# ScalarE takes over the first convolution tap of the FFN up-projection, and the adaLN piece schedule of layer 0's FFN phases is redistributed

A Trainium2 kernel in raw Bass, reviewed for correctness before it was run.

## The reference

~~~python
import jax
import jax.numpy as jnp
from jax import lax
import numpy as np
D_MODEL = 2048
BATCH = 1
SEQ = 256
DEPTH = 2
CHUNK = 64
Q_BLOCK = 128
EPS = 1e-6
M_HEADS = 4
M_DQK = 128
M_DV = 256
F_HEADS = 8
F_DH = 128
G_HEADS = 4
G_DK = 256
G_DV = 512
G_RANK = 16
G_TAU = 16.0
D_FF = 5632
CONV_W = 3
N_EVEN = (DEPTH + 1) // 2
N_ODD = DEPTH // 2
EVEN_SIZES = (M_HEADS * M_DQK, M_HEADS * M_DQK, M_HEADS * M_DV, M_HEADS * M_DV, 2 * M_HEADS,
              F_HEADS * F_DH, F_HEADS * F_DH, F_HEADS * F_DH, F_HEADS)
EVEN_IN = sum(EVEN_SIZES)
EVEN_OUT = M_HEADS * M_DV + F_HEADS * F_DH
ODD_SIZES = (G_HEADS * G_DK, G_HEADS * G_DK, G_HEADS * G_DV, G_HEADS * G_DV, G_RANK)
ODD_IN = sum(ODD_SIZES)
ODD_OUT = G_HEADS * G_DV
kernel_name = "hybrid_mlstm_fox_gla_convffn_block"
def _split(u, sizes):
    return jnp.split(u, np.cumsum(sizes)[:-1].tolist(), axis=-1)
def rms_norm(x, w):
    xf = x.astype(jnp.float32)
    y = xf * lax.rsqrt(jnp.mean(xf * xf, axis=-1, keepdims=True) + EPS)
    return (y * w.astype(jnp.float32)).astype(x.dtype)
def _to_chunks(a):
    b, t, h = a.shape[:3]
    a = a.reshape((b, t // CHUNK, CHUNK, h) + a.shape[3:])
    return jnp.moveaxis(a, (1, 3), (0, 2))
def _from_chunks(a):
    a = jnp.moveaxis(a, (0, 2), (1, 3))
    b, nc, l, h = a.shape[:4]
    return a.reshape((b, nc * l, h) + a.shape[4:])
def mlstm(q, k, v, i_pre, f_pre):
    b, t, h, dk = q.shape
    dv = v.shape[-1]
    f32 = jnp.float32
    qc = _to_chunks(q.astype(f32) * dk ** -0.5)
    kc = _to_chunks(k.astype(f32))
    vc = _to_chunks(v.astype(f32))
    lfc = _to_chunks(jax.nn.log_sigmoid(f_pre.astype(f32)))
    igc = _to_chunks(i_pre.astype(f32))
    causal = jnp.tril(jnp.ones((CHUNK, CHUNK), dtype=bool))
    def step(carry, inp):
        c_st, n_st, m_st = carry
        qb, kb, vb, lf, ig = inp
        cum = jnp.cumsum(lf, axis=-1)
        dmat = cum[..., :, None] - cum[..., None, :] + ig[..., None, :]
        dmat = jnp.where(causal, dmat, -jnp.inf)
        inter = cum + m_st[..., None]
        m_t = jnp.maximum(inter, jnp.max(dmat, axis=-1))
        s = jnp.einsum("bhtd,bhsd->bhts", qb, kb) * jnp.exp(dmat - m_t[..., None])
        g = jnp.exp(inter - m_t)
        num = (jnp.einsum("bhts,bhsv->bhtv", s, vb)
               + g[..., None] * jnp.einsum("bhtd,bhdv->bhtv", qb, c_st))
        den = jnp.sum(s, axis=-1) + g * jnp.einsum("bhtd,bhd->bht", qb, n_st)
        h_out = num / jnp.maximum(jnp.abs(den), jnp.exp(-m_t))[..., None]
        last = cum[..., -1]
        dec = last[..., None] - cum + ig
        m_new = jnp.maximum(last + m_st, jnp.max(dec, axis=-1))
        ws = jnp.exp(dec - m_new[..., None])
        gs = jnp.exp(last + m_st - m_new)
        c_new = gs[..., None, None] * c_st + jnp.einsum("bhs,bhsd,bhsv->bhdv", ws, kb, vb)
        n_new = gs[..., None] * n_st + jnp.einsum("bhs,bhsd->bhd", ws, kb)
        return (c_new, n_new, m_new), h_out
    init = (jnp.zeros((b, h, dk, dv), f32), jnp.zeros((b, h, dk), f32), jnp.zeros((b, h), f32))
    _, hs = lax.scan(step, init, (qc, kc, vc, lfc, igc))
    return _from_chunks(hs)
def forgetting_attention(q, k, v, f_pre):
    b, t, h, d = q.shape
    cum = jnp.cumsum(jax.nn.log_sigmoid(f_pre.astype(jnp.float32)), axis=1).transpose(0, 2, 1)
    nb = t // Q_BLOCK
    q_blocks = q.reshape(b, nb, Q_BLOCK, h, d).transpose(1, 0, 2, 3, 4)
    cum_blocks = cum.reshape(b, h, nb, Q_BLOCK).transpose(2, 0, 1, 3)
    starts = jnp.arange(nb, dtype=jnp.int32) * Q_BLOCK
    key_pos = jnp.arange(t, dtype=jnp.int32)
    scale = d ** -0.5
    def one_block(args):
        qi, cum_i, start = args
        logits = jnp.einsum("bqhd,bkhd->bhqk", qi, k, preferred_element_type=jnp.float32) * scale
        logits = logits + (cum_i[..., :, None] - cum[..., None, :])
        q_pos = start + jnp.arange(Q_BLOCK, dtype=jnp.int32)
        logits = jnp.where(q_pos[:, None] >= key_pos[None, :], logits, -jnp.inf)
        p = jax.nn.softmax(logits, axis=-1)
        return jnp.einsum("bhqk,bkhd->bqhd", p.astype(v.dtype), v)
    out = lax.map(one_block, (q_blocks, cum_blocks, starts))
    return out.transpose(1, 0, 2, 3, 4).reshape(b, t, h, d)
def gla(q, k, v, log_a):
    b, t, h, dk = q.shape
    dv = v.shape[-1]
    f32 = jnp.float32
    qc = _to_chunks(q.astype(f32) * dk ** -0.5)
    kc = _to_chunks(k.astype(f32))
    vc = _to_chunks(v.astype(f32))
    lac = _to_chunks(log_a.astype(f32))
    causal = jnp.tril(jnp.ones((CHUNK, CHUNK), dtype=bool))[:, :, None]
    def step(s_st, inp):
        qb, kb, vb, la = inp
        cum = jnp.cumsum(la, axis=2)
        diff = cum[:, :, :, None, :] - cum[:, :, None, :, :]
        decay = jnp.exp(jnp.where(causal, diff, -jnp.inf))
        attn = jnp.einsum("bhtd,bhsd,bhtsd->bhts", qb, kb, decay)
        o = (jnp.einsum("bhts,bhsv->bhtv", attn, vb)
             + jnp.einsum("bhtd,bhdv->bhtv", qb * jnp.exp(cum), s_st))
        last = cum[:, :, -1:, :]
        s_new = (jnp.exp(last[:, :, 0, :])[..., None] * s_st
                 + jnp.einsum("bhsd,bhsv->bhdv", kb * jnp.exp(last - cum), vb))
        return s_new, o
    _, os_ = lax.scan(step, jnp.zeros((b, h, dk, dv), f32), (qc, kc, vc, lac))
    return _from_chunks(os_)
def even_mixer(h, w_in, m_gate_b, m_norm_w, fox_f_b, w_out):
    b, t, _ = h.shape
    u = h @ w_in
    mq, mk, mv, mo, mg, fq, fk, fv, ff = _split(u, EVEN_SIZES)
    mg = mg + m_gate_b
    hm = mlstm(mq.reshape(b, t, M_HEADS, M_DQK), mk.reshape(b, t, M_HEADS, M_DQK),
               mv.reshape(b, t, M_HEADS, M_DV), mg[..., :M_HEADS], mg[..., M_HEADS:])
    hm = rms_norm(hm.astype(h.dtype), m_norm_w.reshape(M_HEADS, M_DV))
    hm = hm * jax.nn.sigmoid(mo).reshape(b, t, M_HEADS, M_DV)
    hf = forgetting_attention(fq.reshape(b, t, F_HEADS, F_DH), fk.reshape(b, t, F_HEADS, F_DH),
                              fv.reshape(b, t, F_HEADS, F_DH), ff + fox_f_b)
    y = jnp.concatenate([hm.reshape(b, t, -1), hf.reshape(b, t, -1)], axis=-1)
    return y @ w_out
def odd_mixer(h, w_in, a_w2, a_b, g_norm_w, w_out):
    b, t, _ = h.shape
    u = h @ w_in
    gq, gk, gv, gr, ga = _split(u, ODD_SIZES)
    log_a = jax.nn.log_sigmoid((ga @ a_w2 + a_b).astype(jnp.float32)) / G_TAU
    o = gla(gq.reshape(b, t, G_HEADS, G_DK), gk.reshape(b, t, G_HEADS, G_DK),
            gv.reshape(b, t, G_HEADS, G_DV), log_a.reshape(b, t, G_HEADS, G_DK))
    o = rms_norm(o.astype(h.dtype), g_norm_w.reshape(G_HEADS, G_DV))
    o = o * jax.nn.silu(gr).reshape(b, t, G_HEADS, G_DV)
    return o.reshape(b, t, -1) @ w_out
def conv_ffn(h, w_in, conv_w, conv_b, w_out):
    u = h @ w_in
    u = lax.conv_general_dilated(u, conv_w, window_strides=(1,), padding=((CONV_W - 1, 0),),
                                 dimension_numbers=("NWC", "WIO", "NWC"),
                                 feature_group_count=2 * D_FF) + conv_b
    a, g = jnp.split(u, 2, axis=-1)
    return (a * jax.nn.gelu(g, approximate=True)) @ w_out
def setup_inputs(seed: int = 0) -> dict:
    key = jax.random.key(seed)
    ks = jax.random.split(key, 24)
    nrm = jax.random.normal
    d = D_MODEL
    x = nrm(ks[0], (BATCH, SEQ, d), jnp.float32)
    c = nrm(ks[1], (BATCH, d), jnp.float32)
    ada_w = nrm(ks[2], (DEPTH, d, 6 * d), jnp.float32) * (0.5 * d ** -0.5)
    ada_b = 0.02 * nrm(ks[3], (DEPTH, 6 * d), jnp.float32)
    norm_w = 1.0 + 0.05 * nrm(ks[4], (DEPTH, 4, d), jnp.float32)
    even_in_w = nrm(ks[5], (N_EVEN, d, EVEN_IN), jnp.float32) * d ** -0.5
    i_b = 0.1 * nrm(ks[6], (N_EVEN, M_HEADS), jnp.float32)
    f_b = jnp.linspace(3.0, 6.0, M_HEADS)[None, :] + 0.1 * nrm(ks[7], (N_EVEN, M_HEADS), jnp.float32)
    m_gate_b = jnp.concatenate([i_b, f_b], axis=-1)
    m_norm_w = 1.0 + 0.05 * nrm(ks[8], (N_EVEN, M_HEADS * M_DV), jnp.float32)
    fox_f_b = jnp.linspace(1.0, 4.0, F_HEADS)[None, :] + 0.1 * nrm(ks[9], (N_EVEN, F_HEADS), jnp.float32)
    even_out_w = nrm(ks[10], (N_EVEN, EVEN_OUT, d), jnp.float32) * EVEN_OUT ** -0.5
    odd_in_w = nrm(ks[11], (N_ODD, d, ODD_IN), jnp.float32) * d ** -0.5
    gla_a_w2 = nrm(ks[12], (N_ODD, G_RANK, G_HEADS * G_DK), jnp.float32) * G_RANK ** -0.5
    gla_a_b = 0.1 * nrm(ks[13], (N_ODD, G_HEADS * G_DK), jnp.float32)
    gla_norm_w = 1.0 + 0.05 * nrm(ks[14], (N_ODD, G_HEADS * G_DV), jnp.float32)
    odd_out_w = nrm(ks[15], (N_ODD, ODD_OUT, d), jnp.float32) * ODD_OUT ** -0.5
    ffn_in_w = nrm(ks[16], (DEPTH, d, 2 * D_FF), jnp.float32) * d ** -0.5
    ffn_conv_w = nrm(ks[17], (DEPTH, CONV_W, 1, 2 * D_FF), jnp.float32) * CONV_W ** -0.5
    ffn_conv_b = 0.02 * nrm(ks[18], (DEPTH, 2 * D_FF), jnp.float32)
    ffn_out_w = nrm(ks[19], (DEPTH, D_FF, d), jnp.float32) * D_FF ** -0.5
    return {"x": x, "c": c, "ada_w": ada_w, "ada_b": ada_b, "norm_w": norm_w,
            "even_in_w": even_in_w, "m_gate_b": m_gate_b, "m_norm_w": m_norm_w,
            "fox_f_b": fox_f_b, "even_out_w": even_out_w, "odd_in_w": odd_in_w,
            "gla_a_w2": gla_a_w2, "gla_a_b": gla_a_b, "gla_norm_w": gla_norm_w,
            "odd_out_w": odd_out_w, "ffn_in_w": ffn_in_w, "ffn_conv_w": ffn_conv_w,
            "ffn_conv_b": ffn_conv_b, "ffn_out_w": ffn_out_w}
def reference(x, c, ada_w, ada_b, norm_w, even_in_w, m_gate_b, m_norm_w, fox_f_b, even_out_w,
              odd_in_w, gla_a_w2, gla_a_b, gla_norm_w, odd_out_w, ffn_in_w, ffn_conv_w,
              ffn_conv_b, ffn_out_w):
    cond = jax.nn.silu(c)
    for layer in range(DEPTH):
        mod = (cond @ ada_w[layer] + ada_b[layer])[:, None, :]
        sh_m, sc_m, g_m, sh_f, sc_f, g_f = jnp.split(mod, 6, axis=-1)
        h = rms_norm(x, norm_w[layer, 0]) * (1.0 + sc_m) + sh_m
        j = layer // 2
        if layer % 2 == 0:
            y = even_mixer(h, even_in_w[j], m_gate_b[j], m_norm_w[j], fox_f_b[j], even_out_w[j])
        else:
            y = odd_mixer(h, odd_in_w[j], gla_a_w2[j], gla_a_b[j], gla_norm_w[j], odd_out_w[j])
        x = x + g_m * rms_norm(y, norm_w[layer, 1])
        h = rms_norm(x, norm_w[layer, 2]) * (1.0 + sc_f) + sh_f
        y = conv_ffn(h, ffn_in_w[layer], ffn_conv_w[layer], ffn_conv_b[layer], ffn_out_w[layer])
        x = x + g_f * rms_norm(y, norm_w[layer, 3])
    return x
_drawn_inputs = setup_inputs
def setup_inputs(seed=0):
    import zlib
    import numpy as np
    out = dict(_drawn_inputs(seed))
    spreads = {}
    factors = {'m_norm_w': 4.709, 'gla_a_b': 3.974, 'gla_norm_w': 3.87, 'ffn_conv_b': 3.638}
    for name, (base, spread) in spreads.items():
        noise = np.random.default_rng([zlib.crc32(name.encode()), seed]).standard_normal(out[name].shape)
        drawn = base * np.exp(spread * noise) if base else spread * noise
        out[name] = jnp.asarray(drawn.astype(out[name].dtype))
    for name, factor in factors.items():
        out[name] = (out[name] * factor).astype(out[name].dtype)
    return out
~~~

## The kernel before

This version passed the check below.

Parts that the change does not touch are left out, as marked.

~~~python
from contextlib import ExitStack
import numpy as np
import concourse.bass as bass
from concourse import mybir
F32 = mybir.dt.float32
F32R = mybir.dt.float32r
U8 = mybir.dt.uint8
ALU = mybir.AluOpType
ACT = mybir.ActivationFunctionType
AX_X = mybir.AxisListType.X
P = 128
T = 256
TB = T // P
D = 2048
DK = D // P
EPS = 1e-6
LAYERS = 2
M_HEADS, M_DQK, M_DV = 4, 128, 256
F_HEADS, F_DH = 8, 128
G_HEADS, G_DK, G_DV, G_RANK, G_TAU = 4, 256, 512, 16, 16.0
D_FF = 5632
CONV_W = 3
GATES = 16
UNIT = DK * P
RAW_SLOTS, SPLIT_SLOTS = 4, 2
PIECE = 1024
PIECES = D // P * (D // PIECE)
SECTIONS = 6 * LAYERS
ADA_SLOTS, EARLY_SLOTS = 2, 4
HEAD_SLOTS = 8
HEAD_USES = DK // RAW_SLOTS
FF_GROUPS = (16, 16, 12)
LEVELS = 8
NEG = -1e30
class Phase:
    def __init__(self, kind, layer, bodies, units, ada, group=0, dest=0, side=None, side0=0):
        self.kind, self.layer, self.bodies, self.units, self.ada = kind, layer, bodies, units, ada
        self.group, self.dest, self.side, self.side0 = group, dest, side, side0
# ... lines 39 to 44 left out
        self.peel = self.head = 0
    def place(self, n, t, a, pairs):
        self.n0, self.t0, self.a0, self.pairs = n, t, a, pairs
        self.end = n + self.bodies * self.units
        self.a_end = a + self.bodies * self.per_body
        self.closes = self.per_body > 0 and self.a_end % PIECES == 0
        pairs += 2 * self.bodies if self.kind == "ff_up" else 0
        return self.end, t + self.bodies * self.tiles, self.a_end, pairs
    def token_unit(self, j):
        if self.kind == "mixed" and j < 8:
            return j % 2, tail(self)[0][j // 2], j < 2, j >= 6
        tile, g = divmod(j, self.k_units)
        return tile, g, g == 0, g == self.k_units - 1
    def straight(self, i):
        first = self.a0 + i * self.per_body
        return (i < self.head or i >= self.bodies - self.peel
                or any(a % PIECES in (0, PIECES - 1) for a in range(first, first + self.per_body)))
MQ, MK, MO, FQ, FK = 0, 4, 8, 16, 24
GQ, GK, GR = 0, 8, 16
def plan():
    no, down = (0,) * 4, (1, 2, 2, 1) * 4
    phases = [Phase("gates", 0, 1, 1, (0,)),
              Phase("values", 0, 1, 8, (2,) * 8, dest=M_HEADS * M_DV),
              Phase("columns", 0, 2, 4, (3,) * 4, dest=MQ, side="fox"),
              Phase("values", 0, 1, 8, (3, 2) * 4, side="fox", side0=2),
              Phase("columns", 0, 2, 4, (2,) * 4, dest=MO, side="mlstm"),
              Phase("mixed", 0, 1, 16, (0, 0, 0, 1, 1, 2, 2, 2, 2, 2, 2, 2, 2, 2, 0, 0)),
              Phase("ff_up", 0, 8, 4, (1,) * 4, 0), Phase("ff_down", 0, 1, 16, down, 0),
              Phase("ff_up", 0, 8, 4, (1,) * 4, 1), Phase("ff_down", 0, 1, 16, down, 1),
              Phase("ff_up", 0, 6, 4, (1,) * 4, 2),
              Phase("ff_down", 0, 1, 12, (1, 2, 2, 1, 2, 2, 1, 2, 2, 1, 0, 0), 2),
              Phase("gates", 1, 1, 1, (0,)),
              Phase("columns", 1, 4, 4, (2, 1, 2, 1), dest=GQ, side="decay"),
              Phase("values", 1, 2, 8, (0,) * 8, side="gla"),
              Phase("columns", 1, 2, 8, (0,) * 8, dest=GR, side="gla", side0=2),
              Phase("mixed", 1, 1, 16, (0, 0, 0, 0, 1, 1, 1, 2, 2, 2, 2, 2, 2, 1, 0, 0)),
              Phase("ff_up", 1, 8, 4, no, 0), Phase("ff_down", 1, 1, 16, (1,) * 16, 0),
              Phase("ff_up", 1, 8, 4, no, 1), Phase("ff_down", 1, 1, 16, (1,) * 16, 1),
              Phase("ff_up", 1, 6, 4, no, 2), Phase("ff_down", 1, 1, 12, no * 3, 2)]
    state = (0, 0, 2 * PIECES, 0)
    for ph in phases:
        state = ph.place(*state)
        starts_gla = ph.side == "gla" and ph.side0 == 0
# ... lines 88 to 95 left out
PHASES, UNITS = plan()
X_PIECES = ((0, 0, 1024), (0, 1024, 1024), (1, 0, 1024), (1, 1024, 512), (1, 1536, 512))
S_Y, S_X = 16, 24
S_R, S_RHO, S_EPS, S_WARM = 64, 66, 68, 69
CHUNKS = D // 512
PAUSE = next(ph for ph in PHASES if ph.side == "gla").a0
EARLY_END = next(ph for ph in PHASES if ph.side == "mlstm").a0
assert (EARLY_END - 2 * PIECES) % EARLY_SLOTS == 0
def piece_slot(ph, k):
    a = ph.a0 - 2 * PIECES + k
    if ph.a0 < EARLY_END:
# ... lines 107 to 110 left out
V_ADAB = 0
V_NORM = V_ADAB + SECTIONS * DK
V_MNORM = V_NORM + LAYERS * 4 * DK
V_GNORM = V_MNORM + M_HEADS * M_DV // P
V_AB = V_GNORM + G_HEADS * G_DV // P
V_GATEB = V_AB + G_HEADS * G_DK // P
V_COEF = V_GATEB + 1
V_CONV = V_COEF + M_HEADS + F_HEADS
FF_TILES = 2 * D_FF // P
V_END = V_CONV + LAYERS * FF_TILES * (CONV_W + 1)
V_AT = 32 * T
REGION = V_AT + TB * D
OWN = {("ff_up", None): 8, ("columns", "fox"): 6, ("values", "fox"): 12, ("columns", "mlstm"): 14,
       ("values", "gla"): 8, ("columns", "gla"): 8}
class Tally:
    def __init__(self, sem, start=0):
        self.sem, self.base, self.at, self.extra = sem, start, start, 0
    def tick(self, k=1):
        self.at = self.at + k
        self.extra += k
        return k
    def step(self, k=1):
        self.tick(k)
        return self.at
    def enter(self, i, per):
# ... lines 136 to 156 left out
def program(nc, w_dram, head_dram, ada_dram, c_dram, vec_dram, x_dram, ident_dram, causal_dram, blocks_dram, w2_dram, row_dram,
            out_dram):
    with ExitStack() as ctx:
        def sb(name, shape, dt=F32):
            return ctx.enter_context(nc.sbuf_tensor(name, shape, dt))
        def sem(name):
            return ctx.enter_context(nc.semaphore(name))
# ... lines 164 to 235 left out
        bank = [ctx.enter_context(nc.psum_tensor(f"bank{k}", [P, 512], F32)) for k in range(8)]
# ... lines 237 to 269 left out
        s_na = sem("normed_by_scalar")
        s_nv = sem("normed_by_vector")
        s_hh = sem("act_hi_ready")
        s_act = sem("act_ready")
        s_row_out = sem("gamma_row_stored")
        s_row = sem("gamma_row_ready")
        s_gamma = sem("gamma_ready")
        s_gt = sem("gamma_transposed")
        s_rows = sem("gamma_rows_ready")
        s_alpha = sem("alpha_ready")
        s_x = sem("x_updated")
        s_gelu = sem("gelu_ready")
        s_mul = sem("ff_product_ready")
        s_mh = sem("mid_hi_ready")
        s_mid = sem("mid_ready")
        s_store = sem("stored")
        names = ("masks_ready", "gate_abs_exp", "gate_log_ready", "gate_rows_ready",
                 "gate_transposed", "gate_columns_ready", "fox_queries_staged", "fox_values_staged",
                 "fox_row_ready", "fox_scores_ready", "fox_max_ready", "fox_exp_ready", "fox_weights_ready",
                 "fox_transposed", "fox_weights_staged", "fox_attended", "fox_stored",
                 "mlstm_queries_staged", "mlstm_values_staged", "mlstm_row_ready", "mlstm_scores_ready",
                 "mlstm_max_ready", "mlstm_exp_ready", "mlstm_weights_ready", "mlstm_transposed",
                 "mlstm_weights_staged", "mlstm_attended", "mlstm_squares_ready", "mlstm_squares_summed",
                 "mlstm_stored", "loaded_a_w2", "gla_values_staged", "gla_gate_projected",
                 "gla_gate_log_steps", "gla_decays_ready", "gla_head_staged", "gla_level_exponents",
# ... lines 295 to 299 left out
        block = ctx.enter_context(nc.Block())
        def unit(ph, i, j):
            return ph.n0 + i * ph.units + j
        def fox_pair(ph, i, j):
            return ph.side0 + (i if ph.units == 4 else j // 4), j % 4
        @block.sync
        def _(sp):
# ... lines 307 to 312 left out
            def load_piece(a, slot):
                src = ada_dram[bass.ds(a, 1)].rearrange("a p n -> p (a n)")
                sp.dma_start(pieces[slot], src).then_inc(s_piece[slot], 16)
            for kt in range(DK):
                for k in range(4):
# ... lines 318 to 322 left out
                if kt == 0:
                    sp.dma_start(vec[:, :], vec_dram).then_inc(s_in["vec"], 16)
                if kt >= RAW_SLOTS:
                    sp.wait_ge(s_slab, kt - RAW_SLOTS + 1)
# ... lines 327 to 339 left out
            for ph in PHASES:
                def body(i, ph=ph):
                    k = 0
                    for j in range(ph.units):
# ... lines 344 to 346 left out
                            load_unit(n + RAW_SLOTS + 1, (ph.n0 + j + 1) % RAW_SLOTS)
                        if ph.a0 == PAUSE and ph.kind == "mixed" and j == 3:
                            sp.wait_ge(s["gla_stored"], G_HEADS)
                            for more in range(ADA_SLOTS):
                                load_piece(PAUSE + more, more)
                        for _ in range(ph.ada[j]):
                            a = ph.a0 + i * ph.per_body + k
                            if ph.a0 < EARLY_END:
                                ahead = EARLY_SLOTS
                                slot = piece_slot(ph, k)[0]
                                wanted = not isinstance(a, int) or a + ahead < EARLY_END + ADA_SLOTS
                            else:
                                ahead, slot = ADA_SLOTS, k % ADA_SLOTS
                                wanted = not isinstance(a, int) or not (a + ahead >= SECTIONS * PIECES
                                                                        or PAUSE <= a + ahead < PAUSE + ADA_SLOTS)
                            if wanted:
                                sp.wait_ge(s_mac, a + 1)
                                load_piece(a + ahead, slot)
                            k += 1
                if ph.kind == "gates" and ph.layer == 1:
                    sp.wait_ge(s["mlstm_stored"], 2 + M_HEADS)
                    sp.dma_start(g_w2, w2_dram).then_inc(s["loaded_a_w2"], 16)
                straight = ph.per_body > 0 and ph.a_end in (PAUSE, SECTIONS * PIECES)
                kept, ph.peel = ph.peel, max(ph.peel, int(straight))
                repeat(sp, ph, body)
# ... lines 372 to 377 left out
        def _(sc):
            def split(n, slot, raw_slot, uses):
                sc.wait_ge(s_raw[raw_slot], 16 * uses)
                sc.wait_ge(s_unit, n + 1)
                sc.activation(hi[:, slot, :], raw[:, raw_slot, :], ACT.Copy).then_inc(s_hi, 1)
            def split_next(ph, i, j):
# ... lines 384 to 388 left out
            means = Tally(s_mean)
            def root(at_, scale=1.0, bias=0.0):
                sc.wait_ge(s_mean, means.step())
                sc.activation(at_, at_, ACT.Sqrt, bias=bias, scale=scale).then_inc(s_root, 1)
            def token_root(at, size):
                root(stat[:, at:at + size], 1.0 / D, stat[:, S_EPS:S_EPS + 1])
# ... lines 395 to 432 left out
            def square_y(ph, chunk):
                m = 2 * ph.layer + int(ph.kind == "ff_down")
                for tb in range(TB):
                    if tb == 0:
                        sc.wait_ge(s_yt, CHUNKS * m + chunk + 1)
                    else:
                        sc.wait_ge(s_evac, 2 + ph.t0 + chunk + 1)
                    col = S_Y + CHUNKS * tb + chunk
                    done = TB * (CHUNKS * m + chunk) + tb
# ... lines 442 to 455 left out
            def gate_ln():
                sc.wait_ge(s_evac, 2 + 1)
                sc.activation(gate_t1, gates[:, :], ACT.Abs).then_inc(s["gate_abs_exp"], 1)
                sc.wait_ge(s["gate_abs_exp"], 1)
                sc.activation(gate_t1, gate_t1, ACT.Exp, scale=-1.0).then_inc(s["gate_abs_exp"], 1)
                sc.wait_ge(s["gate_abs_exp"], 2)
                sc.activation(gate_t1, gate_t1, ACT.Ln, bias=1.0).then_inc(s["gate_log_ready"], 1)
            def u_tile(k):
                return region[:, bass.ds(k * T, T)]
            def column(c):
                return stat[:, c:c + 1]
            def before_split(ph, i, j):
                if ph.side == "fox":
                    pair, r = fox_pair(ph, i, j)
                    if r == 0:
                        sc.wait_ge(s_hea, 4)
                        sc.wait_ge(s["gate_columns_ready"], 1)
                        for k in range(2):
                            sc.activation(fox_q(k), u_tile(FQ + 2 * pair + k), ACT.Copy,
                                          scale=float(F_DH) ** -0.5).then_inc(s["fox_queries_staged"], 1)
                if ph.side == "mlstm" and j == 0:
                    sc.wait_ge(s["fox_stored"], 2 + F_HEADS)
                    sc.wait_ge(s["mlstm_stored"], 2 * (i + 1))
                    for k in range(2):
                        sc.activation(m_q(k), u_tile(MQ + 2 * i + k), ACT.Copy,
                                      scale=float(M_DQK) ** -0.5).then_inc(s["mlstm_queries_staged"], 1)
                if ph.side == "gla" and j == 0:
                    h = ph.side0 + i
# ... lines 484 to 492 left out
            def exps(h, lv):
# ... lines 494 to 501 left out
                sc.activation(g_e[:, T:2 * T].rearrange("p (n c) -> p n c", c=b), halves(g_r, b, 0), ACT.Exp,
                              scale=1.0 / G_TAU).then_inc(s["gla_level_decays"], 1)
            def after_split(ph, i, j):
                if ph.side == "fox":
# ... lines 506 to 544 left out
                if ph.side == "decay":
# ... lines 546 to 555 left out
                    if j == 2:
                        sc.wait_ge(s["gla_gate_log_steps"], 3 * i + 1)
                        sc.activation(g_abs, g_abs, ACT.Exp, scale=-1.0).then_inc(s["gla_gate_log_steps"], 1)
                    if j == 3:
                        sc.wait_ge(s["gla_gate_log_steps"], 3 * i + 2)
                        sc.activation(g_abs, g_abs, ACT.Ln, bias=1.0).then_inc(s["gla_gate_log_steps"], 1)
                if ph.side == "gla":
                    h = ph.side0 + i
# ... lines 564 to 576 left out
            def gla_root(heads):
                sc.wait_ge(s["gla_mean_ready"], heads)
                sc.activation(g_rstd, g_rstd, ACT.Sqrt, scale=float(G_DK)).then_inc(s["gla_root_ready"], 1)
            def to_act(c):
                sc.activation(act[:, 4 * c:4 * c + 4, 0:T], y[:, 4 * c:4 * c + 4, :], ACT.Copy)\
                  .then_inc(s["gated_hi_ready"], 1)
            def gate_function(ph, c):
                _, gated, gate0, func = tail(ph)
                sc.wait_ge(s_evac, 2 + ph.t0 - (0 if c == gated[-1] else 4))
                at_ = region[:, (gate0 + 4 * c) * T:(gate0 + 4 * c + 4) * T]
                sc.activation(at_, at_, func).then_inc(s["output_gate_ready"], 1)
# ... lines 588 to 590 left out
            def gate_tail(ph):
                if ph.layer == 0:
                    gate_function(ph, 0)
                    sc.wait_ge(s_unit, SPLIT_SLOTS + ph.n0)
                    sc.wait_ge(s["fox_stored"], 2 + F_HEADS)
                    to_act(2)
# ... lines 597 to 600 left out
                else:
                    for c in range(3):
                        gate_function(ph, c)
                    sc.wait_ge(s_unit, SPLIT_SLOTS + ph.n0)
                    gated_to_act(ph, 0)
                    gated_to_act(ph, 1)
            def gate_work(ph, j):
# ... lines 608 to 617 left out
                if ph.layer == 1 and j == 4:
                    gated_to_act(ph, 3)
            def head():
                sc.wait_ge(s_in["c"], 16)
                sc.activation(cond[:, :], cond[:, :], ACT.Silu).then_inc(s_cond, 1)
# ... lines 623 to 626 left out
                for kt in range(DK):
# ... lines 628 to 633 left out
                    sc.activation(y[:, kt, :], y[:, kt, :], ACT.Identity, bias=mod[:, 0, kt:kt + 1],
                                  scale=alpha[:, kt:kt + 1]).then_inc(s_hn, 1)
                    sc.wait_ge(s_hn, kt + 1)
                    sc.activation(act[:, kt, 0:T], y[:, kt, :], ACT.Copy).then_inc(s_hhi, 1)
                split(0, 0, 0, HEAD_USES + 1)
                sc.wait_ge(s_slab, DK)
                for b in range(0, 8, 2):
                    at = (FQ + 2 * b) * T
                    sc.activation(region[:, at:at + 2 * T], bank[b][:, :], ACT.Copy).then_inc(s_hea, 1)
            head()
            def gelu(ph, q, slot):
                sc.wait_ge(s_evac, 2 + ph.t0 + 2 * q + 2)
                sc.wait_ge(s_mul, ph.pairs + q + 1)
                sc.activation(gelu_g[:, slot, :], conv_g[:, slot, :], ACT.Gelu_apprx_tanh).then_inc(s_gelu, 1)
            def to_mid(ph, q, slot):
                sc.wait_ge(s_mul, ph.pairs + q + 3)
                sc.activation(flat(mid[:, bass.ds(q, 1), 0:T]), ff_m[:, slot, :], ACT.Copy).then_inc(s_mh, 1)
            for ph in PHASES:
                if ph.norms:
                    q = 2 * ph.layer + int(ph.kind == "ff_up")
                    split_next(ph, 0, 0)
                    square_x(q)
                    pre_norm(ph)
                if ph.kind == "values" and ph.layer == 0 and ph.side is None:
                    gate_ln()
                if ph.kind == "mixed":
                    gate_tail(ph)
                def body(i, ph=ph):
                    for j in range(ph.units):
                        before_split(ph, i, j)
                        if not (ph.norms and first_body(i) and j == 0):
                            split_next(ph, i, j)
                        after_split(ph, i, j)
                        if ph.kind == "ff_down" and first_body(i) and j == 0:
                            gelu(last_up, 2 * last_up.bodies - 1, 1)
                            to_mid(last_up, 2 * last_up.bodies - 1, 1)
                        if ph.kind == "ff_up" and not (first_body(i) and j < 2):
                            q = 2 * i + (j // 2 - 1)
                            (gelu if j % 2 == 0 else to_mid)(ph, q, (j // 2 + 1) % 2)
                        if ph.kind == "mixed" and first_body(i):
                            gate_work(ph, j)
                        if ph.sums and first_body(i):
                            gamma_row_dmas(ph, j)
                        if ph.sums:
                            if ph.kind == "ff_down" and j == 1:
                                sc.activation(stat[:, S_WARM:S_WARM + 1], stat[:, S_EPS:S_EPS + 1], ACT.Sqrt)
                            if j > 0 and ph.token_unit(j - 1)[3]:
                                square_y(ph, ph.tiles * i + ph.token_unit(j - 1)[0])
                            elif j == 0 and i > 0:
                                square_y(ph, ph.tiles * i - 1)
                if ph.kind == "ff_up" and ph.group > 0:
                    sc.wait_ge(s_unit, SPLIT_SLOTS + ph.n0)
                repeat(sc, ph, body)
                last_up = ph
# ... lines 688 to 691 left out
        def _(gp):
# ... lines 693 to 695 left out
            for ph in PHASES:
# ... lines 697 to 700 left out
                if ph.kind == "values" and ph.layer == 0 and ph.side is None:
                    gp.wait_ge(s_evac, 2 + ph.t0 + ph.tiles)
                    gp.wait_ge(s["gate_columns_ready"], 1)
                    with gp.Fori(0, F_HEADS // 2) as i:
# ... lines 705 to 708 left out
                if ph.side == "mlstm":
                    gp.wait_ge(s_evac, 2 + ph.t0)
                    gp.wait_ge(s["fox_stored"], 2 + F_HEADS)
                    with gp.Fori(0, M_HEADS // 2) as i:
# ... lines 713 to 716 left out
                if ph.side == "gla" and ph.side0 == 0:
                    def stage_values(h, ph=ph):
                        gp.wait_ge(s_evac, 2 + ph.t0 + h + 1)
                        if not first_body(h):
                            gp.wait_ge(s["gla_squares_summed"], h)
                        gp.tensor_copy(g_v, values[:, :, bass.ds(h * G_DV, G_DV)]).then_inc(s["gla_values_staged"], 1)
                    stage_values(0)
                    with gp.Fori(1, G_HEADS) as h:
                        stage_values(h)
                if ph.kind == "ff_up":
                    def body(i, ph=ph):
                        for slot in range(2):
# ... lines 729 to 731 left out
                            gp.tensor_tensor(ff_m[:, slot, :], conv_a[:, slot, :], gelu_g[:, slot, :],
                                             ALU.mult).then_inc(s_mul, 1)
                            gp.wait_ge(s_mh, p)
                            gp.tensor_tensor(flat(mid[:, at_, T:2 * T]), ff_m[:, slot, :],
# ... lines 736 to 738 left out
        def _(ve):
            own = Tally(s_v)
            roots = Tally(s_root)
            def mine():
                ve.wait_ge(s_v, own.at)
            def split(n, slot, raw_slot):
                ve.wait_ge(s_hi, n + 1)
# ... lines 746 to 755 left out
            def close_section(sec):
                two = part[:, sec % 2 * PIECES:(sec % 2 + 1) * PIECES].rearrange("p (k two) -> p k two", two=2)
                ve.wait_ge(s_mac, (sec + 1) * PIECES)
                ve.tensor_tensor(mod[:, sec, :], two[:, :, 0], two[:, :, 1], ALU.add).then_inc(s_pair, 1)
                ve.wait_ge(s_pair, sec + 1)
                ve.tensor_tensor(mod[:, sec, :], mod[:, sec, :], vec[:, V_ADAB + sec * DK:V_ADAB + (sec + 1) * DK],
                                 ALU.add).then_inc(s_mod, 1)
            def rstd(dst, src, width):
                mean(dst, src, width)
                rooted(dst)
            def mean(dst, src, width):
                ve.tensor_scalar(dst, src, 1.0 / width, EPS, ALU.mult, ALU.add).then_inc(s_mean, 1)
            def rooted(dst):
                ve.wait_ge(s_root, roots.step())
                ve.reciprocal(dst, dst).then_inc(s_v, own.tick())
                mine()
            def norm_weight(layer, part):
# ... lines 773 to 775 left out
                ve.scalar_tensor_tensor(out=alpha[:, :], in0=mod[:, scl, :], scalar=1.0, in1=vec[:, w:w + DK],
                                        op0=ALU.add, op1=ALU.mult).then_inc(s_alpha, 1)
            def x_sum(q, tb):
                ve.wait_ge(s_xsq, len(X_PIECES) * q + (2, 5)[tb])
                ve.tensor_reduce(stat[:, S_RHO + tb:S_RHO + tb + 1], stat[:, S_X + 3 * tb:S_X + 3 * tb + 3], AX_X,
                                 ALU.add).then_inc(s_mean, 1)
            def x_diag(q, tb):
                rho = stat[:, S_RHO + tb:S_RHO + tb + 1]
                rooted(rho)
                ve.tensor_scalar(diag[:, tb, :], ident[:, :], rho, None, ALU.mult).then_inc(s_diag, 1)
            def pre_norm(ph):
                q = 2 * ph.layer + int(ph.kind == "ff_up")
# ... lines 788 to 809 left out
            def gate_weight(layer, part):
                w = V_NORM + (4 * layer + 2 * part + 1) * DK
                ve.wait_ge(s_mod, 6 * layer + 3 * part + 3)
                ve.tensor_tensor(gamma[:, :], mod[:, 6 * layer + 3 * part + 2, :], vec[:, w:w + DK],
                                 ALU.mult).then_inc(s_gamma, 1)
            def gamma_to_rows(ph):
                m = 2 * ph.layer + int(ph.kind == "ff_down")
                ve.wait_ge(s_gt, m + 1)
                ve.tensor_copy(gamma_rows, bank[4][0:DK, 0:P]).then_inc(s_rows, 1)
            def by_gamma(ph, chunk, first=0, last=TB):
# ... lines 820 to 824 left out
                ve.tensor_tensor(yt[:, first:last, at], yt[:, first:last, at],
                                 gamma_row[:, at].unsqueeze(1).broadcast_to([P, last - first, 512]),
                                 ALU.mult).then_inc(s_yg, 1)
            def post_norm(ph, between):
                last = ph is PHASES[-1]
# ... lines 830 to 832 left out
                ve.wait_ge(s_ysq, TB * CHUNKS * (m + 1))
                ve.tensor_reduce(r, split2(stat[:, S_Y:S_Y + TB * CHUNKS]), AX_X, ALU.add).then_inc(s_mean, 1)
                by_gamma(ph, CHUNKS - 1, 1, 2)
                between()
                rooted(r)
                ve.wait_ge(s_yg, (CHUNKS + 1) * (m + 1))
                for k, (tb, at, size) in enumerate(X_PIECES):
# ... lines 840 to 842 left out
                    ve.scalar_tensor_tensor(out=x_at, in0=yt[:, tb, at:at + size], scalar=r[:, tb:tb + 1], in1=x_at,
                                            op0=ALU.mult, op1=ALU.add).then_inc(s_x, 1)
                if not last:
                    x_diag(m + 1, 0)
# ... lines 847 to 922 left out
            def after_split(ph, i, j):
# ... lines 924 to 957 left out
                if ph.side == "gla":
                    h = ph.side0 + i
                    if j == 0:
                        if not first_body(h):
                            ve.wait_ge(s["gla_attended"], h)
                        ve.memset(g_s[:, :, :], 0.0).then_inc(s_v, own.tick())
                        mine()
                        scale(h, 1)
# ... lines 966 to 1016 left out
            def gate(ph, c):
# ... lines 1018 to 1020 left out
                ve.tensor_tensor(four, four, split2(region[:, (gate0 + 4 * c) * T:(gate0 + 4 * c + 4) * T], 4),
                                 ALU.mult).then_inc(s["gated"], 1)
            def low_part(ph, c):
                k = tail(ph)[0].index(c)
# ... lines 1025 to 1063 left out
            ve.memset(stat[:, S_X + 2:S_X + 3], 0.0)
            ve.memset(stat[:, S_EPS:S_EPS + 1], EPS).then_inc(s_v, own.tick())
            mine()
            ve.sem_inc(s_lo, RAW_SLOTS)
# ... lines 1068 to 1072 left out
            def head_modulation(kt):
                ve.wait_ge(s_mac, 4 * kt + 4)
                for sec in (1, 0):
                    two = part[:, sec * PIECES + 2 * kt:sec * PIECES + 2 * kt + 2]
                    i_ = ve.scalar_tensor_tensor(out=mod[:, sec, kt:kt + 1], in0=two[:, 0:1], scalar=two[:, 1:2],
                                                 in1=vec[:, V_ADAB + sec * DK + kt:V_ADAB + sec * DK + kt + 1],
                                                 op0=ALU.add, op1=ALU.add)
                i_.then_inc(s_v, own.tick())
                mine()
                ve.scalar_tensor_tensor(out=alpha[:, kt:kt + 1], in0=mod[:, 1, kt:kt + 1], scalar=1.0,
                                        in1=vec[:, V_NORM + kt:V_NORM + kt + 1], op0=ALU.add,
                                        op1=ALU.mult).then_inc(s_hmod, 1)
            def head_low(kt):
                ve.wait_ge(s_hhi, kt + 1)
                ve.tensor_tensor(act[:, kt, T:2 * T], y[:, kt, :], act[:, kt, 0:T].bitcast(F32),
                                 ALU.subtract).then_inc(s_hact, 1)
            def head():
                ve.wait_ge(s_in["ident"], 16)
                for tb in range(TB):
# ... lines 1092 to 1094 left out
                for kt in range(DK):
# ... lines 1096 to 1101 left out
                    if kt == 0:
                        ve.wait_ge(s_in["vec"], 16)
                    head_modulation(kt)
                    if kt == 0:
# ... lines 1106 to 1117 left out
            for ph in PHASES:
# ... lines 1119 to 1127 left out
                if ph.kind == "mixed":
                    gate_tail(ph)
                if ph.kind == "ff_down" and ph.sums:
                    gate_weight(ph.layer, 1)
                late_gamma = (8, 9, 13) if ph.kind == "mixed" else (7, 8, 10)
                def body(i, ph=ph, late_gamma=late_gamma):
                    k = 0
                    def sum_piece(k):
                        a = ph.a0 + i * ph.per_body + k
                        first = isinstance(a, int) and a % PIECES == 0
                        if first and (k > 0 or ph.side == "mlstm" or not first_body(i)):
                            close_section(a // PIECES - 1)
                        slot, use, per_body = piece_slot(ph, k)
                        ve.wait_ge(s_piece[slot], 16 * (use + i * per_body + 1))
                        start_ = (ph.a0 + ph.now * ph.per_body + k) % (2 * PIECES) - ph.now * ph.per_body
                        summed(pieces[slot], k % 2, start_ + i * ph.per_body).then_inc(s_mac, 1)
                    for j in range(ph.units):
                        before_split(ph, i, j)
                        if not (ph.norms and first_body(i) and j == 0):
                            split_next(ph, i, j)
                        after_split(ph, i, j)
                        if ph.kind == "mixed" and first_body(i):
                            gate_work(ph, j)
                            if j == 0:
                                gate_weight(ph.layer, 0)
                        if ph.sums:
                            if j == (2 if ph.kind == "mixed" else 3):
                                gamma_to_rows(ph)
                            if j in late_gamma:
                                by_gamma(ph, late_gamma.index(j))
                        if ph.kind == "columns" and ph.side == "gla" and i == ph.bodies - 1 and j == ph.units - 1:
                            mixer = PHASES[PHASES.index(ph) + 1]
                            gate(mixer, 0)
                            gate(mixer, 1)
                        if ph.ada[j] > 0:
                            sum_piece(k)
                        n = unit(ph, i, j)
                        tile, _, _, complete = ph.token_unit(j) if ph.tokens else (j, 0, True, True)
                        tile_no = ph.t0 + tile
                        tile_ps = bank[2 * (tile_no % 2)][:, 0:T]
                        if complete:
                            ve.wait_ge(s_unit, SPLIT_SLOTS + n + 1)
                        if ph.tokens and complete:
                            at_ = bass.ds(ph.dest + (i * ph.tiles + tile) * 512, 512)
                            for tb in range(TB):
                                tok_ps = bank[2 * (tile_no % 2) + tb][:, :]
                                if ph.kind == "values":
                                    i_ = ve.tensor_copy(values[:, tb, at_], tok_ps)
                                elif ph.kind == "ff_down" and ph.group > 0:
                                    i_ = ve.tensor_tensor(yt[:, tb, at_], yt[:, tb, at_], tok_ps, ALU.add)
                                else:
                                    i_ = ve.tensor_copy(yt[:, tb, at_], tok_ps)
                                if ph.sums and tb == 0:
                                    i_.then_inc(s_yt, 1)
                            i_.then_inc(s_evac, 1)
                        elif ph.kind == "gates":
                            bias = vec[0:GATES, V_GATEB:V_GATEB + 1] if ph.layer == 0 else 0.0
                            ve.tensor_scalar(gates[:, :], tile_ps[0:GATES], bias, None, ALU.add).then_inc(s_evac, 1)
                        elif ph.kind == "columns":
                            ve.tensor_copy(region[:, bass.ds((ph.dest + ph.units * i + j) * T, T)], tile_ps)\
                              .then_inc(s_evac, 1)
                        elif ph.kind == "ff_up":
                            slot, is_g = j // 2, j % 2
                            out_ = (conv_g if is_g else conv_a)[:, slot, :]
                            ch = V_CONV + (ph.layer * FF_TILES + 2 * sum(FF_GROUPS[:ph.group]) + j) * (CONV_W + 1)
                            ch = ch + i * ph.units * (CONV_W + 1)
                            if not is_g:
                                ve.wait_ge(s_mul, (ph.pairs + slot + 1) + 2 * i)
                            ve.tensor_scalar(out_, tile_ps, vec[:, bass.ds(ch + 2, 1)], vec[:, bass.ds(ch + 3, 1)],
                                             ALU.mult, ALU.add).then_inc(s_v, own.tick())
                            mine()
                            ve.scalar_tensor_tensor(out=out_[:, 1:T], in0=tile_ps[:, 0:T - 1],
                                                    scalar=vec[:, bass.ds(ch + 1, 1)], in1=out_[:, 1:T],
                                                    op0=ALU.mult, op1=ALU.add).then_inc(s_v, own.tick())
                            mine()
                            ve.scalar_tensor_tensor(out=out_[:, 2:T], in0=tile_ps[:, 0:T - 2],
                                                    scalar=vec[:, bass.ds(ch, 1)], in1=out_[:, 2:T],
                                                    op0=ALU.mult, op1=ALU.add).then_inc(s_evac, 1)
                        after_evac(ph, i, j)
                        for more in range(1, ph.ada[j]):
                            sum_piece(k + more)
                        k += ph.ada[j]
                per = OWN.get((ph.kind, ph.side), 0)
# ... lines 1211 to 1231 left out
        def _(pe):
            def x_block(to, kt, tb):
                at = (kt % 2) * T + tb * P
                return pe.matmul(to[:, at:at + P], x[:, tb, kt * P:(kt + 1) * P], diag[:, tb, :], start=True, stop=True)
            def head():
                for tb in range(TB):
                    pe.wait_ge(s_diag, tb + 1)
# ... lines 1239 to 1352 left out
            def decay_work(ph, i, j):
                if j == 0:
                    pe.wait_ge(s["loaded_a_w2"], 16)
                    pe.wait_ge(s_evac, 2 + ph.t0)
                    if not first_body(i):
                        pe.wait_ge(s["gla_gate_log_steps"], 3 * i)
# ... lines 1359 to 1478 left out
def kernel(x, c, ada_w, ada_b, norm_w, even_in_w, m_gate_b, m_norm_w, fox_f_b, even_out_w, odd_in_w, gla_a_w2,
# ... lines 1480 to 1569 left out
    aps = [nc.dram_tensor(k, v.shape, mybir.dt.from_np(v.dtype), kind="ExternalInput").ap()
           for k, v in arrays.items()]
    row = nc.dram_tensor("gamma_scratch", (1, D), F32, kind="Internal").ap()
    out = nc.dram_tensor("x_out", (P, TB, D), F32, kind="ExternalOutput").ap()
# ... lines 1574 to 1577 left out
~~~

## The change

The first tap of the causal depthwise convolution, with its bias, moves from VectorE to ScalarE as one Identity activation that reads the PSUM tile with per-channel scale and bias. VectorE then adds only the two shifted taps after a wait on the new semaphore `s_tap`. With VectorE time freed in `ff_up`, the layer 0 `ff_up` bodies consume five adaLN pieces each instead of four, and the `ff_down` phases consume fewer. Because five is odd against two piece slots, those bodies are unrolled and take slot and use count from the absolute piece index.

~~~diff
--- before.py
+++ after.py
@@ -56,24 +56,24 @@
         tile, g = divmod(j, self.k_units)
         return tile, g, g == 0, g == self.k_units - 1
     def straight(self, i):
         first = self.a0 + i * self.per_body
-        return (i < self.head or i >= self.bodies - self.peel
+        return (i < self.head or i >= self.bodies - self.peel or self.per_body % ADA_SLOTS != 0
                 or any(a % PIECES in (0, PIECES - 1) for a in range(first, first + self.per_body)))
 MQ, MK, MO, FQ, FK = 0, 4, 8, 16, 24
 GQ, GK, GR = 0, 8, 16
 def plan():
-    no, down = (0,) * 4, (1, 2, 2, 1) * 4
+    no, down, up = (0,) * 4, (1,) * 16, (2, 1, 1, 1)
     phases = [Phase("gates", 0, 1, 1, (0,)),
               Phase("values", 0, 1, 8, (2,) * 8, dest=M_HEADS * M_DV),
               Phase("columns", 0, 2, 4, (3,) * 4, dest=MQ, side="fox"),
               Phase("values", 0, 1, 8, (3, 2) * 4, side="fox", side0=2),
               Phase("columns", 0, 2, 4, (2,) * 4, dest=MO, side="mlstm"),
               Phase("mixed", 0, 1, 16, (0, 0, 0, 1, 1, 2, 2, 2, 2, 2, 2, 2, 2, 2, 0, 0)),
-              Phase("ff_up", 0, 8, 4, (1,) * 4, 0), Phase("ff_down", 0, 1, 16, down, 0),
-              Phase("ff_up", 0, 8, 4, (1,) * 4, 1), Phase("ff_down", 0, 1, 16, down, 1),
-              Phase("ff_up", 0, 6, 4, (1,) * 4, 2),
-              Phase("ff_down", 0, 1, 12, (1, 2, 2, 1, 2, 2, 1, 2, 2, 1, 0, 0), 2),
+              Phase("ff_up", 0, 8, 4, up, 0), Phase("ff_down", 0, 1, 16, down, 0),
+              Phase("ff_up", 0, 8, 4, up, 1), Phase("ff_down", 0, 1, 16, down, 1),
+              Phase("ff_up", 0, 6, 4, up, 2),
+              Phase("ff_down", 0, 1, 12, (2, 2, 2, 1, 0, 0, 0, 0, 1, 1, 1, 0), 2),
               Phase("gates", 1, 1, 1, (0,)),
               Phase("columns", 1, 4, 4, (2, 1, 2, 1), dest=GQ, side="decay"),
               Phase("values", 1, 2, 8, (0,) * 8, side="gla"),
               Phase("columns", 1, 2, 8, (0,) * 8, dest=GR, side="gla", side0=2),
@@ -119,9 +119,9 @@
 FF_TILES = 2 * D_FF // P
 V_END = V_CONV + LAYERS * FF_TILES * (CONV_W + 1)
 V_AT = 32 * T
 REGION = V_AT + TB * D
-OWN = {("ff_up", None): 8, ("columns", "fox"): 6, ("values", "fox"): 12, ("columns", "mlstm"): 14,
+OWN = {("ff_up", None): 4, ("columns", "fox"): 6, ("values", "fox"): 12, ("columns", "mlstm"): 14,
        ("values", "gla"): 8, ("columns", "gla"): 8}
 class Tally:
     def __init__(self, sem, start=0):
         self.sem, self.base, self.at, self.extra = sem, start, start, 0
@@ -278,8 +278,9 @@
         s_rows = sem("gamma_rows_ready")
         s_alpha = sem("alpha_ready")
         s_x = sem("x_updated")
         s_gelu = sem("gelu_ready")
+        s_tap = sem("first_tap_ready")
         s_mul = sem("ff_product_ready")
         s_mh = sem("mid_hi_ready")
         s_mid = sem("mid_ready")
         s_store = sem("stored")
@@ -355,9 +356,10 @@
                                 ahead = EARLY_SLOTS
                                 slot = piece_slot(ph, k)[0]
                                 wanted = not isinstance(a, int) or a + ahead < EARLY_END + ADA_SLOTS
                             else:
-                                ahead, slot = ADA_SLOTS, k % ADA_SLOTS
+                                ahead = ADA_SLOTS
+                                slot = piece_slot(ph, k + (i * ph.per_body if ph.per_body % ADA_SLOTS != 0 else 0))[0]
                                 wanted = not isinstance(a, int) or not (a + ahead >= SECTIONS * PIECES
                                                                         or PAUSE <= a + ahead < PAUSE + ADA_SLOTS)
                             if wanted:
                                 sp.wait_ge(s_mac, a + 1)
@@ -644,8 +646,18 @@
             def gelu(ph, q, slot):
                 sc.wait_ge(s_evac, 2 + ph.t0 + 2 * q + 2)
                 sc.wait_ge(s_mul, ph.pairs + q + 1)
                 sc.activation(gelu_g[:, slot, :], conv_g[:, slot, :], ACT.Gelu_apprx_tanh).then_inc(s_gelu, 1)
+            def first_tap(ph, i, j):
+                slot, is_g = j // 2, j % 2
+                out_ = (conv_g if is_g else conv_a)[:, slot, :]
+                ch = V_CONV + (ph.layer * FF_TILES + 2 * sum(FF_GROUPS[:ph.group]) + j) * (CONV_W + 1)
+                ch = ch + i * ph.units * (CONV_W + 1)
+                sc.wait_ge(s_unit, SPLIT_SLOTS + unit(ph, i, j) + 1)
+                if not is_g:
+                    sc.wait_ge(s_mul, (ph.pairs + slot + 1) + 2 * i)
+                sc.activation(out_, bank[2 * ((ph.t0 + j) % 2)][:, 0:T], ACT.Identity, bias=vec[:, bass.ds(ch + 3, 1)],
+                              scale=vec[:, bass.ds(ch + 2, 1)]).then_inc(s_tap, 1)
             def to_mid(ph, q, slot):
                 sc.wait_ge(s_mul, ph.pairs + q + 3)
                 sc.activation(flat(mid[:, bass.ds(q, 1), 0:T]), ff_m[:, slot, :], ACT.Copy).then_inc(s_mh, 1)
             for ph in PHASES:
@@ -669,8 +681,10 @@
                             to_mid(last_up, 2 * last_up.bodies - 1, 1)
                         if ph.kind == "ff_up" and not (first_body(i) and j < 2):
                             q = 2 * i + (j // 2 - 1)
                             (gelu if j % 2 == 0 else to_mid)(ph, q, (j // 2 + 1) % 2)
+                        if ph.kind == "ff_up":
+                            first_tap(ph, i, j)
                         if ph.kind == "mixed" and first_body(i):
                             gate_work(ph, j)
                         if ph.sums and first_body(i):
                             gamma_row_dmas(ph, j)
@@ -1136,10 +1150,14 @@
                         a = ph.a0 + i * ph.per_body + k
                         first = isinstance(a, int) and a % PIECES == 0
                         if first and (k > 0 or ph.side == "mlstm" or not first_body(i)):
                             close_section(a // PIECES - 1)
-                        slot, use, per_body = piece_slot(ph, k)
-                        ve.wait_ge(s_piece[slot], 16 * (use + i * per_body + 1))
+                        if ph.per_body % ADA_SLOTS != 0:
+                            slot, use, _ = piece_slot(ph, i * ph.per_body + k)
+                            ve.wait_ge(s_piece[slot], 16 * (use + 1))
+                        else:
+                            slot, use, per_body = piece_slot(ph, k)
+                            ve.wait_ge(s_piece[slot], 16 * (use + i * per_body + 1))
                         start_ = (ph.a0 + ph.now * ph.per_body + k) % (2 * PIECES) - ph.now * ph.per_body
                         summed(pieces[slot], k % 2, start_ + i * ph.per_body).then_inc(s_mac, 1)
                     for j in range(ph.units):
                         before_split(ph, i, j)
@@ -1164,9 +1182,9 @@
                         n = unit(ph, i, j)
                         tile, _, _, complete = ph.token_unit(j) if ph.tokens else (j, 0, True, True)
                         tile_no = ph.t0 + tile
                         tile_ps = bank[2 * (tile_no % 2)][:, 0:T]
-                        if complete:
+                        if complete and ph.kind != "ff_up":
                             ve.wait_ge(s_unit, SPLIT_SLOTS + n + 1)
                         if ph.tokens and complete:
                             at_ = bass.ds(ph.dest + (i * ph.tiles + tile) * 512, 512)
                             for tb in range(TB):
@@ -1190,13 +1208,9 @@
                             slot, is_g = j // 2, j % 2
                             out_ = (conv_g if is_g else conv_a)[:, slot, :]
                             ch = V_CONV + (ph.layer * FF_TILES + 2 * sum(FF_GROUPS[:ph.group]) + j) * (CONV_W + 1)
                             ch = ch + i * ph.units * (CONV_W + 1)
-                            if not is_g:
-                                ve.wait_ge(s_mul, (ph.pairs + slot + 1) + 2 * i)
-                            ve.tensor_scalar(out_, tile_ps, vec[:, bass.ds(ch + 2, 1)], vec[:, bass.ds(ch + 3, 1)],
-                                             ALU.mult, ALU.add).then_inc(s_v, own.tick())
-                            mine()
+                            ve.wait_ge(s_tap, 2 * ph.pairs + ph.units * i + j + 1)
                             ve.scalar_tensor_tensor(out=out_[:, 1:T], in0=tile_ps[:, 0:T - 1],
                                                     scalar=vec[:, bass.ds(ch + 1, 1)], in1=out_[:, 1:T],
                                                     op0=ALU.mult, op1=ALU.add).then_inc(s_v, own.tick())
                             mine()
~~~

## The check

The check is the build for the chip, then a run in the instruction-level simulator with its race detector on. The run must end, and the outputs must be finite and agree with the reference within bounds. The ways it can end:

A. it passes
B. a data race: two accesses to the same memory (SBUF, PSUM or DRAM) that nothing orders, a PSUM bank conflict among them
C. a semaphore race: a wait that different increments can meet, or an increment or clear that is not ordered with a wait and can change what the wait sees
D. deadlock or hang: instructions wait on each other for ever, whether the build finds the cycle, the simulator stops, or the run times out
E. NaN or inf turns up in an output or on the way
F. wrong values: finite, but they differ from the reference by more than the check allows
G. a read of memory that was never written or still holds another tile's data, or an access out of bounds
H. the build refuses the kernel: no space, an operand or instruction that the hardware rules do not allow, or a check of the builder such as low-precision accumulation
I. the chip stops the program with an error

## The review, before the run

**Piece totals.** `ff_up` 0 covers pieces 160–199, `ff_down` 0 200–215, `ff_up` 1 216–255, `ff_down` 1 256–271, `ff_up` 2 272–301 and `ff_down` 2 302–311. Decay still starts at 312 and PAUSE stays at 336, so later phases do not shift.

**Section closes.** With PIECES = 32, piece 192 is body 6, k=2; 224 is body 1, k=3; 288 is body 3, k=1. All have k>0, so `close_section` runs. `ff_up` 1 ends at 256, so `ph.closes` covers it, as it did for the old `ff_up` 0 ending at 192. Sections 5 to 8 close before their readers.

**Piece slots.** The unrolled bodies pass `i * ph.per_body + k` to `piece_slot` on VectorE, and SyncE does the same. The reload of a+2 uses the slot of a, after `sp.wait_ge(s_mac, a + 1)`. Slots and uses agree.

**Contraction half (least trusted).** The consumer line is unchanged: `summed(pieces[slot], k % 2, start_ + i * ph.per_body)`.
- PIECE is 1024 and D is 2048. `close_section` views `part` as `(k two)` and adds `two[:, :, 0]` to `two[:, :, 1]`. Piece a is therefore contraction half a % 2 of output tile a // 2.
- The column can be a register value in a loop, so the half of `cond` likely comes in statically. `k % 2` is then the argument that carries it; slots are computed separately.
- `k % 2` equals a % 2 only when a0 + i·per_body is even. Every old late phase had even per_body. Now it is 5.
- `ff_up` 0, body 1: a0 + 5 = 165. At k=0 the piece is 165, half 1, but half 0 is passed. All five pieces 165–169 take the wrong half of `cond`, and so do 175–179, 185–189 and 195–199.
- In section 5, local pieces 5–9, 15–19 and 25–29 are wrong. That touches output tiles 2, 3, 4, 7, 8, 9, 12, 13 and 14: nine of the sixteen tiles of layer 0's `g_f`.
- `ff_up` 1 spoils 221–225, 231–235, 241–245 and 251–255. `ff_up` 2 spoils 277–281, 287–291 and 297–301. Sections 6 to 9 are hit as well.
- The products are finite, but each is a dot product with an unrelated vector. `ada_w` has scale 0.5·d^-0.5, so the modulation error is a few tenths, far beyond rounding.

The body of `summed` is not shown. If the argument only picked a scratch buffer, this would be harmless, but then the half would have to come from the column.

**First tap, PSUM.** ScalarE waits `s_unit >= SPLIT_SLOTS + unit + 1` and reads `bank[2 * ((ph.t0 + j) % 2)]`, the same bank as `tile_ps`. VectorE reads it only after `s_tap`. PE's reuse is gated by `s_evac`, which follows the tap. Neighbouring tiles use banks 0 and 2, so the engines do not meet in the bank × quadrant collision that the Trainium skill's PSUM page describes.

**First tap, SBUF.** `conv_a` reuse waits on `s_mul` for product q-2. `conv_g` reuse is covered by the same earlier wait, since that product needs its gelu. Column 0 reaches GpSimd through `s_tap`, then `s_evac`, then `s_gelu`.

**Counts.** Taps before a phase number 2·pairs, and `2 * ph.pairs + ph.units * i + j + 1` matches over all trips. OWN drops from 8 to 4: one tick per unit, four units.

**Deadlock.** ScalarE issues the split of unit n+1 before it waits on unit n. PE's unit n needs splits already issued and the evacuation of n-2. Gelu q-1 waits on the evacuation of n-1, whose tap came one iteration earlier. No cycle is found.

**Operands and numerics.** Identity with pointer scale and bias is already used in the head; the affine is one fused multiply-add (the Trainium skill, ScalarE: Activation LUTs). Each VectorE tap has one PSUM input. Register-offset pointers on ScalarE in layer 1's loops are a small build risk.

Chances: A 9%, B 2%, C 2%, D 2%, E 1%, F 80%, G 1%, H 2%, I 1%.

Forecast: F

## The result

The version gave wrong values.

~~~text
output 0 (1, 256, 2048): relative error 3.749e-01 (under 2e-2 is asked for); farthest at (0, 135, 1547): 5.414678573608398 for 1.017607569694519
~~~

## Why

**The fault.** The change gives layer 0's `ff_up` bodies an odd number of adaLN pieces, `up = (2, 1, 1, 1)`, while VectorE still derives a piece's half from the body-local counter: `summed(pieces[slot], k % 2, start_ + i * ph.per_body).then_inc(s_mac, 1)`.

With D = 2048 and PIECE = 1024, PIECES is 32. `close_section` views `part` as pairs and adds `two[:, :, 0]` to `two[:, :, 1]`, so pieces 2t and 2t+1 are the two contraction halves of output tile t. The half that belongs to piece a is a % 2.

`k % 2` equals a % 2 only if `ph.a0 + i * ph.per_body` is even. Before the change, every phase that consumes pieces started at an even piece and had an even count per body (for `ff_up`, four). The local counter was then as good as the absolute one. With five per body, every odd trip starts on an odd piece.

**The arithmetic.** `ff_up` group 0 starts at 160. In trip 1 the pieces are 165 to 169 with k from 0 to 4. The half passed is 0, 1, 0, 1, 0, where 1, 0, 1, 0, 1 is due. Trips 3, 5 and 7 fail alike.
- Group 1 starts at 216 and also has four bad trips of five pieces.
- Group 2 starts at 272 and has three.
- In all, 55 pieces meet the wrong half of the condition vector.

In section 5, layer 0's `g_f`, the bad pieces are 165–169, 175–179 and 185–189. They spoil output tiles 2, 3, 4, 7, 8, 9, 12, 13 and 14. Sections 6 to 9, layer 1's `sh_m`, `sc_m`, `g_m` and `sh_f`, are spoiled in part.

By the printed calls, each piece is still read from its own slot after its wait, and the run reports neither a race nor a hang; the wrong products are finite. This agrees with a relative error of 3.749e-01. The farthest element lies at feature 1547, and 1547 // 128 = 12, one of the spoiled tiles of `g_f`. That is weak support, since nine of sixteen tiles are spoiled there.

**Repair (not run).** Pass the half of the absolute piece where the count is odd:

`half = (i * ph.per_body + k) % 2 if ph.per_body % ADA_SLOTS != 0 else k % 2`

Then call `summed(pieces[slot], half, ...)`. Every phase's a0 is even, so this equals a % 2. In those phases `i` must already be a Python integer: the new condition in `straight` unrolls the bodies, and `pieces[slot]` is indexed from it. Returning `up` to an even count per body would also avoid the fault, but needs the `ff_down` schedules balanced again. If the second argument selects the half as inferred, the first would remove this fault, because each piece would meet its own half.

**Unrelated parts, by reading.** `first_tap` applies the same scale and bias to the same bank, `s_tap` counts four per trip against `2 * ph.pairs + ph.units * i + j + 1`, and `OWN` drops to the one tick left per unit.

**Not settled.** The body of `summed` is left out. That its second argument selects the half of the condition vector is inferred: the slot is passed separately and the column may be a register. `piece_slot` and the setting of `ph.now` are also left out. One run with one error line does not separate these from the explanation above, nor from a fault in the first tap.

## On a chip

Yes: if the half is chosen as inferred, the wrong operand is fixed in the built instructions, so a chip would compute the same wrong modulation and raise no error. This rests on the code and the simulator's wrong values; nothing was run on a chip.

## The review in hindsight

The review named the fault and the right letter. The step that decided it was to ask what the unchanged argument `k % 2` had relied on: "`k % 2` equals a % 2 only when a0 + i·per_body is even." It then counted trip 1 of `ff_up` 0 from piece 165 and listed the spoiled tiles, among them tile 12, where the run's farthest element lies. It also said that `summed` was not visible and gave the reason for reading its argument as the half.

At least one statement is firmer than its basis. "Slots and uses agree" was reasoned from the calls to `piece_slot`, not from its body. The column index through `ph.now` was not examined. Neither affected the forecast.

## What to carry to other kernels

When a change alters how many items a loop body consumes, list every expression that takes a parity or a modulus of the body-local counter, not only slot and semaphore indices. Where the local counter's modulus stands for that of the absolute index, the two agree only if the start of every trip is a multiple of that modulus; work out the second trip with real numbers. Here the slot and use count were moved to the absolute index while the `k % 2` passed to `summed` stayed local. This slip left the ordering intact and the values finite, and it was the comparison with the reference that showed it.
